# A change to a kernel

A Trainium2 kernel in raw Bass. Each change is traced through the code before it is run; then its result is given, and at the end why.

## The inputs

From the reference program:

~~~python
D_MODEL = 1024
BATCH = 1
SEQ = 512
DEPTH = 1
DEC_BATCH = 8
DEC_SEQ = 4
PAST_LEN = 4096
PAGE_SIZE = 128
SSD_INNER = D_MODEL
SSD_HEADDIM = 64
SSD_HEADS = SSD_INNER // SSD_HEADDIM
SSD_GROUPS = 2
SSD_REP = SSD_HEADS // SSD_GROUPS
SSD_STATE = 128
SSD_CONV = 4
SSD_CONV_DIM = SSD_INNER + 2 * SSD_GROUPS * SSD_STATE
CHUNK = 128
M_HEADS = 4
M_INNER = D_MODEL
M_HEADDIM = M_INNER // M_HEADS
POOL_WINDOWS = (2, 4, 8, 16)
POOL_GROUPS = len(POOL_WINDOWS)
POOL_WIDTH = D_MODEL
POOL_GW = POOL_WIDTH // POOL_GROUPS
POOL_BUF = max(POOL_WINDOWS) - 1
N_BRANCH = 3
N_EGROUPS = 4
EXP_PER_GROUP = 4
N_EXPERTS = N_EGROUPS * EXP_PER_GROUP
TOP_K = 2
D_FF_E = D_MODEL // 4
ALPHA = (2 * DEPTH) ** 0.25
BETA = (8 * DEPTH) ** -0.25
LN_EPS = 1e-5
RMS_EPS = 1e-6
_IN_SIZES = (SSD_INNER, SSD_CONV_DIM, SSD_HEADS,
             M_INNER, M_INNER, M_INNER, M_HEADS, M_HEADS, M_INNER,
             POOL_WIDTH,
             N_BRANCH * D_MODEL)
IN_DIM = sum(_IN_SIZES)
~~~

The reference program's inputs, by name, type and shape:

~~~text
x_prompt: float32 [1, 512, 1024]
x_sample: float32 [8, 4, 1024]
state_ssd: float32 [1, 8, 16, 64, 128]
state_conv: float32 [1, 8, 3, 1536]
state_mlstm_C: float32 [1, 8, 4, 256, 256]
state_mlstm_n: float32 [1, 8, 4, 256]
state_mlstm_m: float32 [1, 8, 4]
state_pool: float32 [1, 8, 15, 1024]
c_prompt: float32 [1, 1024]
c_sample: float32 [8, 1024]
w_ada_mix: float32 [1, 1024, 3072]
b_ada_mix: float32 [1, 3072]
w_in: float32 [1, 1024, 10776]
conv_w: float32 [1, 4, 1536]
conv_b: float32 [1, 1536]
ssd_A_log: float32 [1, 16]
ssd_dt_bias: float32 [1, 16]
ssd_D: float32 [1, 16]
ssd_norm_w: float32 [1, 1024]
mlstm_gate_b: float32 [1, 8]
mlstm_norm_w: float32 [1, 1024]
pool_w: float32 [1, 4, 256, 256]
pool_scale: float32 [1, 1024]
gate_b: float32 [1, 3072]
w_br_ssd: float32 [1, 1024, 1024]
w_br_mlstm: float32 [1, 1024, 1024]
w_br_pool: float32 [1, 1024, 1024]
w_out: float32 [1, 1024, 1024]
ln1_g: float32 [1, 1024]
ln1_b: float32 [1, 1024]
w_ada_ffn: float32 [1, 1024, 3072]
b_ada_ffn: float32 [1, 3072]
w_rt_group: float32 [1, 1024, 4]
b_rt_group: float32 [1, 4]
w_rt_expert: float32 [1, 1024, 16]
b_rt_expert: float32 [1, 16]
w_e_gate: float32 [1, 16, 1024, 256]
w_e_up: float32 [1, 16, 1024, 256]
w_e_down: float32 [1, 16, 256, 1024]
ln2_g: float32 [1, 1024]
ln2_b: float32 [1, 1024]
~~~

## The kernel

This version passes the check below. Parts that the changes do not touch are left out, as marked.

~~~python
from contextlib import ExitStack
import concourse.bass as bass
from concourse import mybir
F32 = mybir.dt.float32
U32 = mybir.dt.uint32
ALU = mybir.AluOpType
ACT = mybir.ActivationFunctionType
AX = mybir.AxisListType
P = 128
D = 1024
KT = D // P
TP, NSEQ, TS = 512, 8, 4
# ... lines 13 to 40 left out
def counts():
    at, groups, accs, g, a = {}, [], {}, 0, 0
    for b, (name, i) in enumerate(ORDER):
        at[name, i] = b
# ... lines 45 to 48 left out
    return at, groups + [g], accs
# ... lines 50 to 52 left out
NE = 16
XB = (2 * NT - 1) // P
NB = NE + XB
NBUF = 3
CST = {}
_at = 0
for _n, _w in (("ident", P), ("one", P), ("mean", P), ("mask", P), ("mask16", P), ("smask", 32), ("smask16", 32),
# ... lines 60 to 71 left out
def program(nc, wstream, xT, cT, cst, vec, wgate, segm, wrt, wexp, ssd0, conv0, caug0, m0, pool0, pool_raw,
            yT, ssd_p, conv_p, cm_p, mm_p, pool_p, ssd_s, conv_s, cm_s, mm_s, pool_s, pool_old,
            slots, u2rows, yrows):
    with ExitStack() as ctx:
        def sb(name, shape):
            return ctx.enter_context(nc.sbuf_tensor(name, shape, F32))
        def sem(name):
            return ctx.enter_context(nc.semaphore(name))
# ... lines 80 to 98 left out
        work = sb("work", [P, 8256])
        PS = ctx.enter_context(nc.psum_tensor("PS", [P, 8, 512], F32))
        def cc(name, rows=P):
            a, w = CST[name]
            return C[0:rows, a:a + w]
        def vv(name, i, n=1):
            a, _ = VEC[name]
            return V[:, a + i:a + i + n]
        ident, one, mean = cc("ident"), cc("one"), cc("mean")
        seqcol = cc("seqcol").rearrange("p (j t) -> p j t", j=NSEQ)
        wg = gs[:, 0, :].rearrange("p (k m) -> p k m", k=KT)
        seg0 = gs[:, 1, :]
        def carve(sizes):
            out, at = [], 0
            for n in sizes:
                out.append(work[:, at:at + n])
                at += n
            return out
        xdt, xw, Es, cbm, Bt, ytok, sT, CTm = carve([1024, 1024, 2048, 256, 256, 1024, 1024, 512])
        xs4 = sb("xs4", [P, 10, 4, 32])
        xs = xs4[:, :, 0, :]
        xsC = sb("xsC", [P, 2, 32])
        Btm = Es[:, 1024:1536].rearrange("p (q n) -> p q n", q=2)
        def s0t(g, j):
            tile, at = (0, j * 512) if g == 0 else (8, j * 512) if j < 4 else (28, (j - 4) * 512)
            return proj[:, tile:min(tile + 8, 32), :].rearrange("p a t -> p (a t)")[:, at:at + 512]
        def s0h(g, q):
            tile, at = ((0, 2048 * q), (8 + 20 * q, 0))[g]
            return proj[:, tile:min(tile + 8, 32), :].rearrange("p a t -> p (a t)")[:, at:at + 2048]
        no_rows = proj[:, 28:30, :].rearrange("p a t -> p (a t)")[:, 0:D]
        SQ = [G[:, i, :] for i in (0, 1, 4, 6)]
        cpad = merged[:].rearrange("p a t -> p (a t)")
        hist = cpad[:, 0:288].rearrange("p (i j k) -> p i j k", i=12, j=NSEQ)
        sx = cpad[:, 512:512 + 12 * 56].rearrange("p (i j k) -> p i j k", i=12, j=NSEQ)
        cin = cpad[:, 1536:1536 + 2 * NT].rearrange("p (b t) -> p b t", b=2)
        tail = cpad[:, 2720:2720 + 12 * 35].rearrange("p (i t) -> p i t", i=12)
        padP = [cpad[:, i * 1054:(i + 1) * 1054].rearrange("p (a t) -> p a t", a=2) for i in range(2)]
        padS = [cpad[:, 2108 + i * 304:2108 + (i + 1) * 304].rearrange("p (a j t) -> p a j t", a=2, j=NSEQ) for i in range(2)]
        phist = cpad[:, 3392:4352].rearrange("p (i j t) -> p i j t", i=8, j=NSEQ)
        upt = proj[:, 20:28, :]
        vaug_, kw, Em, qs, CT_, kwm_, caug_ = carve([1028, 1024, 512, 1024, 2056, 512, 2056])
        vaug = vaug_.rearrange("p (h v) -> p h v", h=4)
        CT = CT_.rearrange("p (h k v) -> p h k v", h=4, k=2)
        caug = caug_.rearrange("p (b j v) -> p b j v", b=2, j=4)
        CB = [caug[:, 0], caug[:, 1]] + [proj[:, a:a + 4, :].rearrange("p a t -> p (a t)")[:, i * 1028:(i + 1) * 1028]
                                         .rearrange("p (j v) -> p j v", j=4) for a in (8, 28) for i in range(2)]
        NCB = len(CB)
        sflat = xs4[:].rearrange("p a r t -> p (a r t)")
        hbuf, hstat = sflat[:, 0:1024], sflat[:, 1024:1088]
        scores = [kwm_[:, 0:256], kwm_[:, 256:512]]
        krep = kw.rearrange("p (i r t) -> p i r t", i=8, r=4)
        vrep = qs.rearrange("p (i r t) -> p i r t", i=8, r=4)
        vs, kws, qm_ = vaug_[:, 0:257], vaug_[:, 257:513], vaug_[:, 513:1025]
        qm = qm_.rearrange("p (k j t) -> p k j t", k=2, j=NSEQ)
        km = Em.rearrange("p (q d) -> p q d", q=2)
        nb, qss, Ems = kwm_[:, 0:257], kwm_[:, 257:321], kwm_[:, 321:353]
        pf = proj[:].rearrange("p a t -> p (a t)")
        rg = ring[:].rearrange("p r f -> p (r f)")
        E3 = [rg[:, 0:6144], pf[:, 0:6144], pf[:, 6144:12288]]
        Y3 = [pf[:, 12288 + i * 1024:12288 + (i + 1) * 1024] for i in range(3)]
# ... lines 159 to 165 stand in the diff
        zeros = ridx[:, 0:NB]
        n_further = ridx[0:1, 48 + XB:49 + XB]
        def row16(h, m=P):
            return ident[0:16, h:h + 1].to_broadcast([16, m])
        def row4(h, m=P):
            return ident[64:68, 64 + h:65 + h].to_broadcast([4, m])
        def acc(p):
            return PS[:, 2 * p:2 * p + 2, 0:HALF]
        def banks(b, n):
            return PS[:, b:b + n, :].rearrange("p b f -> p (b f)")
        def halves(t):
            return t.rearrange("p (h t) -> p h t", h=2)
        w_loaded = [sem(f"w_loaded{i}") for i in range(RING)]
        group_done = sem("group_done")
        acc_free = [sem("acc_free0"), sem("acc_free1")]
        small_loaded, x_loaded, rows_in_loaded = sem("small_loaded"), sem("x_loaded"), sem("rows_in_loaded")
        dve_step, act_step = sem("dve_step"), sem("act_step")
        ada_rows, ada_psum = sem("ada_rows"), sem("ada_psum")
        ada_ready, u_ready, gates_psum, xrow_ready, rabs_ready = (
            sem("ada_ready"), sem("u_ready"), sem("gates_psum"), sem("xrow_ready"), sem("rabs_ready"))
        rexp_ready, rw_ready, rln_ready, cumd_ready, rowexp_ready, rows_ready = (
            sem("rexp_ready"), sem("rw_ready"), sem("rln_ready"), sem("cumd_ready"), sem("rowexp_ready"),
            sem("rows_ready"))
        tok_psum, tok_ready, m_ready = sem("tok_psum"), sem("tok_ready"), sem("m_ready")
        conv_x, conv_tail, conv_in_loaded, conv_pre, conv_silu, z_silu = (
            sem(n) for n in ("conv_x", "conv_tail", "conv_in_loaded", "conv_pre", "conv_silu", "z_silu"))
        ssd_xb, ssd_bc, ssd_bt, ssd_seg, ssd_exp, ssd_w, ssd_yp, ssd_ytok, ssd_st, ssd_stdone, ssd_yTp, ssd_out = (
            sem(n) for n in ("ssd_xb", "ssd_bc", "ssd_bt", "ssd_seg", "ssd_exp", "ssd_w", "ssd_yp", "ssd_ytok",
                             "ssd_st", "ssd_stdone", "ssd_yTp", "ssd_out"))
        ssd_masks, s0_loaded, ssd_upd, ssd_updone = sem("ssd_masks"), sem("s0_loaded"), sem("ssd_upd"), sem("ssd_updone")
        sq_ready, ssq_psum, sd_ready, br_ready, gate_ready, gate_used = (
            sem("sq_ready"), sem("ssq_psum"), sem("sd_ready"), sem("br_ready"), sem("gate_ready"), sem("gate_used"))
        evac_qk, og_ready = sem("evac_qk"), sem("og_ready")
        ml_kv, ml_sc, ml_va, ml_d, ml_exp, ml_w, ml_qs, ml_num, ml_h, ml_sd, ml_hn, ml_hT, ml_out = (
            sem(n) for n in ("ml_kv", "ml_sc", "ml_va", "ml_d", "ml_exp", "ml_w", "ml_qs", "ml_num", "ml_h",
                             "ml_sd", "ml_hn", "ml_hT", "ml_out"))
        ml_st, ml_stdone, ml_upd, ml_updone, ml_rows, ml_rep, ml_inter, ml_nb = (
            sem(n) for n in ("ml_st", "ml_stdone", "ml_upd", "ml_updone", "ml_rows", "ml_rep", "ml_inter", "ml_nb"))
        caug_moved = [sem(f"caug_moved{i}") for i in range(NCB)]
        up_copied, phist_loaded, pool_step, pool_d, evac_pool, xr_loaded, r_ready = (
            sem(n) for n in ("up_copied", "phist_loaded", "pool_step", "pool_d", "evac_pool", "xr_loaded", "r_ready"))
        xs_ready, rep_psum = sem("xs_ready"), sem("rep_psum")
        ln_mu, ln_cen, ln_sq, ln_var, ln_sd, ln_norm, ln_done = (
            sem(n) for n in ("ln_mu", "ln_cen", "ln_sq", "ln_var", "ln_sd", "ln_norm", "ln_done"))
        u2_ready, rt_psum, rt_d, rt_e, rt_dd, rt_e2 = (
            sem(n) for n in ("u2_ready", "rt_psum", "rt_d", "rt_e", "rt_dd", "rt_e2"))
        ohs_ready, cnt_psum, cnt_used, pos_ready, list_zeroed, list_written, list_loaded, u2p, u2r_ready, u2_stored = (
            sem(n) for n in ("ohs_ready", "cnt_psum", "cnt_used", "pos_ready", "list_zeroed", "list_written", "list_loaded", "u2p",
                             "u2r_ready", "u2_stored"))
# ... lines 215 to 222 stand in the diff
            sem(n) for n in ("moe_ready", "moeT_psum", "moeT_ready", "zero_ready", "r2_ready"))
        rows_zeroed, cT_loaded = sem("rows_zeroed"), sem("cT_loaded")
        y_out, out_tile, rtT_psum, rtT_ready = sem("y_out"), sem("out_tile"), sem("rtT_psum"), sem("rtT_ready")
        stored = sem("stored")
        block = ctx.enter_context(nc.Block())
        @block.sync
        def _(sp):
            sp.dma_start(cTs[:], cT).then_inc(cT_loaded, 16)
            for i in range(RING):
                sp.dma_start(ring[:, i, :], wstream[i]).then_inc(w_loaded[i], 16)
                if i == 0:
                    sp.dma_start(C[:], cst).then_inc(small_loaded, 16)
                    sp.dma_start(V[:], vec).then_inc(small_loaded, 16)
            for b in range(RING, NBLOCKS):
                sp.wait_ge(group_done, GROUPS[b - RING + 1])
                sp.dma_start(ring[:, b % RING, :], wstream[b]).then_inc(w_loaded[b % RING], 16)
            sp.wait_ge(group_done, GROUPS[NBLOCKS])
            def expert_block(b, it=None):
                i = b % NBUF
                if b < NE:
                    src = wexp[b] if it is None else wexp[bass.ds(it * NBUF + b, 1)].rearrange("o p c -> (o p) c")
                else:
                    e = sp.value_load(ridx[0:1, 48 + b - NE:49 + b - NE], min_val=0, max_val=NE - 1)
                    src = wexp[bass.ds(e, 1)].rearrange("o p c -> (o p) c")
                sp.dma_start(E3[i], src).then_inc(e_loaded[i], 16)
            def result_block(b, it=None):
                v = b + 1
                sp.wait_ge(y_ready, v if it is None else it * NBUF + v)
                dst = yrows.rearrange("(p b) d -> p b d", b=NB)
                dst = dst[:, b, :] if it is None else dst[:, bass.ds(it * NBUF + b, 1), :].rearrange("p o d -> p (o d)")
                sp.dma_start(dst, Y3[b % NBUF]).then_inc(y_stored[b % NBUF], 16)
            expert_block(0)
            sp.wait_ge(ln_done, KT)
            for b in range(1, NBUF):
                expert_block(b)
            turns = (NE - NBUF) // NBUF
            with sp.Fori(0, turns) as it:
                for b in range(NBUF, 2 * NBUF):
                    sp.wait_ge(y_psum, it * NBUF + (b - NBUF + 1))
                    expert_block(b, it)
                    result_block(b - NBUF, it)
            for b in range((turns + 1) * NBUF, NE):
                sp.wait_ge(y_psum, b - NBUF + 1)
                expert_block(b)
                result_block(b - NBUF)
            for b in range(NE - NBUF, NE):
                result_block(b)
            sp.wait_ge(pos_ready, 1)
            further = sp.value_load(n_further, min_val=0, max_val=XB)
            with sp.If(further > 0):
                for b in range(NE, NB):
                    if b >= NE + NBUF:
                        sp.wait_ge(y_psum, b - NBUF + 1)
                    expert_block(b)
                    if b >= NE + NBUF:
                        result_block(b - NBUF)
                for b in range(NB - NBUF, NB):
                    result_block(b)
            for i in range(0, KT, 2):
                sp.wait_ge(ln_done, KT + i + 2)
# ... lines 283 to 285 left out
        def _(pool):
# ... lines 287 to 399 left out
            def rows_block(b):
                if b >= NBUF:
                    pool.wait_ge(xt_psum, b - NBUF + 1)
# ... lines 403 to 421 left out
        def _(pe):
            mm = nc.tensor.matmul
# ... lines 424 to 427 left out
            def dense_part(name, i, rhs, mi, first, last_):
                b, a = AT[name, i], ACCS[name, i]
                if first == 0:
                    wait_block(b)
                    pe.wait_ge(acc_free[mi], a // 2 + 1)
                for kt in range(first, last_):
                    for h in range(2):
                        last = mm(acc(mi)[:, h, :], wblk(b % RING, kt, mi), rhs[:, kt, h * HALF:(h + 1) * HALF],
# ... lines 436 to 449 left out
            def ada_block(n):
# ... lines 451 to 454 left out
                for r in range(2):
                    for j in range(4):
                        kt = 2 * j + r
                        last = mm(PS[32 * j:32 * j + 32, 4 + n % 2, 0:256], cTs[:, kt, :],
# ... lines 459 to 461 left out
            def ada_fold(n):
                pe.wait_ge(ada_rows, n + 1)
                pe.wait_ge(small_loaded, 32)
                for m in range(2):
                    last = mm(PS[:, 7, (2 * n + m) * 9:(2 * n + m + 1) * 9], arow[:, n % 2, m * P:(m + 1) * P], cc("fold")[:, 0:9],
# ... lines 467 to 476 left out
            for h in range(2):
                for kt in range(KT):
                    last = mm(PS[0:68, 4 + h, 0:HALF], wg[:, kt, :], uT[:, kt, h * HALF:(h + 1) * HALF],
# ... lines 480 to 486 left out
            for c, (t0, L) in enumerate(CHUNKS):
                for i, (g, r0, n) in enumerate(((6, 0, 16), (2, 0, 16), (3, 0, 16), (4, 0, 16),
                                                (1, 64, 4), (5, 64, 4), (0, 64, 4), (6, 64, 4))):
                    bank, col = (6, c * 64 + 16 * i) if i < 4 else (7, c * 16 + 4 * (i - 4))
                    nc.tensor.transpose(PS[0:L, bank, col:col + n], G[r0:r0 + n, g, t0:t0 + L],
                                        ident[r0:r0 + n, r0:r0 + n])
            mm(PS[:, 6, 320:512], one[0:16, :], G[0:16, 1, 0:192], start=True, stop=True)
            mm(PS[:, 7, 80:128], one[64:68, :], G[64:68, 2, 0:48], start=True, stop=True).then_inc(tok_psum, 1)
            for i in range(4, 6):
                if i == 5:
                    pe.wait_ge(tok_ready, 3)
                    mm(PS[:, 6, 0:80], cc("rep", 32), tg[0:32, 4, :], start=True, stop=True).then_inc(rep_psum, 1)
# ... lines 499 to 504 left out
            def ssd_in(s):
# ... lines 506 to 510 left out
                for i in range(4):
                    nc.tensor.transpose(PS[:, 4, i * P:(i + 1) * P], proj[:, 4 * g + i, cols], ident)
                nc.tensor.transpose(PS[:, 5, 0:P], proj[:, 8 + g, cols], ident)
                mm(PS[:, 5, 256:256 + P], proj[:, 8 + g, cols], proj[:, 10 + g, cols],
                   start=True, stop=True).then_inc(ssd_xb, 1)
            def ssd_rows(s):
# ... lines 517 to 520 left out
                for h in range(8):
                    last = mm(banks(6, 2)[:, h * P:(h + 1) * P], row16(8 * g + h), G[0:16, 2, cols],
                              start=True, stop=True)
                last.then_inc(ssd_bc, 1)
            def ssd_mid(s):
# ... lines 526 to 528 left out
                for h in range(8 * g, 8 * g + 8):
                    last = mm(PS[:, 4, (h - 8 * g) * 64:(h - 8 * g + 1) * 64], Es[:, h * P:(h + 1) * P],
                              xdt[:, h * 64:(h + 1) * 64], start=True, stop=True)
                if c:
                    last = mm(PS[:, 7, :], proj[:, 10 + g, cols], sT[:, g * 512:(g + 1) * 512],
# ... lines 534 to 536 left out
                mm(PS[:, 5, :], Bt[:, g * P:(g + 1) * P], xw[:, g * 512:(g + 1) * 512],
                   start=True, stop=True).then_inc(ssd_st, 1)
            def ssd_back(s):
                _, g = STEPS[s]
                pe.wait_ge(ssd_ytok, s + 1)
                for i in range(4):
                    last = nc.tensor.transpose(PS[:, 6, i * P:(i + 1) * P],
                                               ytok[:, (4 * g + i) * P:(4 * g + i + 1) * P], ident)
                last.then_inc(ssd_yTp, 1)
            def pool_linear(n0, n1):
# ... lines 547 to 549 left out
                for n in range(n0, n1):
# ... lines 551 to 553 left out
                    for k in range(2):
                        for h in range(2):
                            last = mm(acc(n % 2)[:, h, :], ring[:, b0 % RING, (g * 2 + k) * 256 + m * P:(g * 2 + k) * 256 + m * P + P],
# ... lines 557 to 587 left out
            for i in range(8):
                nc.tensor.transpose(banks(4, 2)[:, i * P:(i + 1) * P], four(i), ident)
            pe.wait_ge(ssd_out, NS)
            for g in range(2):
                nc.tensor.transpose(PS[:, 6, g * P:(g + 1) * P], four(8 + g), ident)
            for g in range(2):
                last = mm(PS[0:L, 6, 256 + g * L:256 + (g + 1) * L], xs[:, 8 + g, :], xsC[:, g, :],
                          start=True, stop=True)
            last.then_inc(ssd_xb, 1)
            for h in range(16):
                last = mm(PS[0:L, 7, h * L:(h + 1) * L], row16(h, L), G[0:16, 2, cols], start=True, stop=True)
# ... lines 599 to 601 left out
            for h in range(16):
                mm(banks(4, 2)[0:L, h * 64:(h + 1) * 64], Es[0:L, h * L:(h + 1) * L], xdt[0:L, h * 64:(h + 1) * 64],
# ... lines 604 to 607 left out
            for g in range(2):
                for q in range(2):
                    for r in range(4):
                        j = 4 * q + r
                        last = mm(PS[32 * r:32 * r + 32, 6 + g, :], CTm[:, (g * NSEQ + j) * 32:(g * NSEQ + j) * 32 + 32],
# ... lines 613 to 616 left out
            for i in range(8):
                last = mm(PS[:, 4, i * L:(i + 1) * L], ytok[:, i * P:(i + 1) * P], cc("fold"), start=True, stop=True)
# ... lines 619 to 621 left out
            def sample_update(n):
# ... lines 623 to 625 left out
                for r in range(4):
                    last = mm(PS[:, 4 + r, :], Btm[32 * r:32 * r + 32, q, g * P:(g + 1) * P],
# ... lines 628 to 638 left out
            for kt in range(KT):
                pe.wait_ge(sq_ready, kt + 1)
                for h in range(2):
                    last = mm(PS[:, 4 + h, 0:HALF], mean, SQ[kt % 4][:, h * HALF:(h + 1) * HALF], start=kt == 0, stop=kt == KT - 1)
# ... lines 643 to 662 left out
            def ml_front(s):
# ... lines 664 to 668 left out
                for i in range(4):
                    nc.tensor.transpose(PS[:, 4, i * P:(i + 1) * P], proj[:, qkv_tile(8 + 4 * g + i), cols], ident)
                for i in range(4):
                    last = nc.tensor.transpose(PS[:, 5, i * P:(i + 1) * P], proj[:, qkv_tile(16 + 4 * g + i), cols], ident)
                last.then_inc(ml_kv, 1)
                for r in range(2):
                    for j in range(2):
                        last = mm(PS[:, 7, (2 * r + j) * P:(2 * r + j + 1) * P], row4(2 * g + j),
                                  G[64:68, 3 + 2 * r, cols], start=True, stop=True)
                last.then_inc(ml_rows, 1)
            def ml_scores(s):
# ... lines 680 to 683 left out
                for j in range(2):
                    for k in range(2):
                        t = 2 * (2 * g + j) + k
                        last = mm(PS[:, 6, j * P:(j + 1) * P], proj[:, qkv_tile(8 + t), cols], proj[:, t, cols],
                                  start=k == 0, stop=k == 1)
                last.then_inc(ml_sc, 1)
            def ml_mid(s):
# ... lines 691 to 694 left out
                for j in range(2):
                    h = 2 * g + j
                    last = mm(PS[:, 4 + j, 0:257], Em[:, h * P:(h + 1) * P], vaug[:, h, :], start=True, stop=c == 0)
                    if c:
                        for k in range(2):
                            last = mm(PS[:, 4 + j, 0:257], qs[:, (2 * h + k) * P:(2 * h + k + 1) * P], CT[:, h, k, :],
                                      start=False, stop=k == 1)
                last.then_inc(ml_num, 1)
            def ml_states(s, j):
                h = 2 * STEPS[s][1] + j
                for k in range(2):
                    if j:
                        pe.wait_ge(ml_upd, 4 * s + k + 1)
                    mm(PS[:, 6 + k, 0:257], kw[:, h * 256 + k * P:h * 256 + (k + 1) * P], vaug[:, h, :],
                       start=True, stop=True).then_inc(ml_st, 1)
            def ml_back(s):
# ... lines 711 to 713 left out
                for i in range(4):
                    last = nc.tensor.transpose(PS[:, 6, i * P:(i + 1) * P],
                                               hbuf[:, (4 * g + i) * P:(4 * g + i + 1) * P], ident)
# ... lines 717 to 732 left out
            def sample_head(h):
# ... lines 734 to 737 left out
                for k in range(2):
                    nc.tensor.transpose(PS[:, 4, k * P:(k + 1) * P], krep[:, 2 * h + k].rearrange("p r t -> p (r t)"), ident)
                for k in range(2):
                    last = nc.tensor.transpose(PS[:, 6, k * P:(k + 1) * P], vrep[:, 2 * h + k].rearrange("p r t -> p (r t)"), ident)
                last.then_inc(ml_kv, 1)
                mm(PS[0:L, 5, L:2 * L], row4(h, L), G[64:68, 3, cols], start=True, stop=True)
                mm(PS[:, 5, 2 * L:3 * L], row4(h), G[64:68, 5, cols], start=True, stop=True)
                for k in range(2):
                    last = mm(PS[0:L, 5, 0:L], krep[:, 2 * h + k, 0, :], proj[:, 2 * h + k, cols], start=k == 0, stop=k == 1)
# ... lines 747 to 751 left out
                mm(PS[0:L, 4, 0:257], Ems[0:L, :], vs[0:L, :], start=True, stop=False)
                for q in range(4):
                    i, k, jh = 4 * h + q, q // 2, q % 2
                    pe.wait_ge(caug_moved[i % NCB], 32 * (i // NCB) + 16)
                    for r in range(4):
                        last = mm(PS[32 * r:32 * r + 32, 4, 0:257], qm[:, k, 4 * jh + r, :], CB[i % NCB][:, r, :],
# ... lines 758 to 760 left out
                    for r in range(4):
# ... lines 762 to 764 left out
                        mm(PS[:, 5 + m % 3, 0:257], km[32 * r:32 * r + 32, jh, k * P:(k + 1) * P], vs[32 * r:32 * r + 32, :],
# ... lines 766 to 769 left out
                mm(PS[0:L, 4, 0:257], cc("fold"), nb, start=True, stop=True).then_inc(ml_num, 1)
                fill(HEAD_FILL[2])
                pe.wait_ge(ml_hn, NS + h + 1)
                for k in range(2):
                    last = nc.tensor.transpose(PS[:, 4, k * L:(k + 1) * L], hbuf[0:L, h * 256 + k * P:h * 256 + (k + 1) * P],
                                               ident[0:L, 0:L])
# ... lines 776 to 779 left out
            fill(16 * len(FILL) - filled[0])
            pe.wait_ge(ml_out, NS + 4)
            for i in range(4):
                dense_block("br1", i, proj[:, 0:8, :])
            pe.wait_ge(gate_used, 24)
            def mean_tile(n, kt, src):
                pe.wait_ge(r_ready, KT * n + kt + 1)
                for h in range(2):
                    last = mm(PS[:, 4 + h, 0:HALF], mean, src[:, kt, h * HALF:(h + 1) * HALF], start=kt == 0, stop=kt == KT - 1)
                if kt == KT - 1:
                    last.then_inc(ln_mu, 1)
            def variance(n, sq):
                for kt in range(KT):
                    pe.wait_ge(ln_sq, KT * n + kt + 1)
                    for h in range(2):
                        last = mm(PS[:, 6 + h, 0:HALF], mean, sq[:, kt, h * HALF:(h + 1) * HALF], start=kt == 0, stop=kt == KT - 1)
                last.then_inc(ln_var, 1)
            for i in range(4):
                dense_block("out", i, merged)
                if i:
                    mean_tile(0, 2 * i - 2, proj)
                    mean_tile(0, 2 * i - 1, proj)
            mean_tile(0, 6, proj)
            mean_tile(0, 7, proj)
            variance(0, proj[:, 16:24, :])
            for kt in range(KT):
                pe.wait_ge(u2_ready, kt + 1)
                for h in range(2):
                    last = mm(PS[0:20, 4 + h, 0:HALF], wr[:, kt, :], uT[:, kt, h * HALF:(h + 1) * HALF],
                              start=kt == 0, stop=kt == KT - 1)
            last.then_inc(rtT_psum, 1)
            pe.wait_ge(rtT_ready, 1)
            for c, (t0, L) in enumerate(CHUNKS):
                last = nc.tensor.transpose(PS[0:L, 4, c * 20:(c + 1) * 20], gs[0:20, 0, t0:t0 + L], ident[0:20, 0:20])
            last.then_inc(rt_psum, 1)
            for c, (t0, L) in enumerate(CHUNKS):
                b = 2 * (c % 2)
                if c >= 2:
                    pe.wait_ge(u2r_ready, c - 1)
                for kt in range(KT):
                    last = nc.tensor.transpose(banks(b, 2)[0:L, kt * P:(kt + 1) * P], uT[:, kt, t0:t0 + L], ident)
                last.then_inc(u2p, 1)
            pe.wait_ge(ohs_ready, 1)
            for c, (t0, L) in enumerate(CHUNKS):
                for k in range(c + 1):
                    mm(PS[0:L, 4, c * NE:(c + 1) * NE], (one if k < c else cc("mask"))[:, 0:L], rt[:, k, 96:112],
                       start=k == 0, stop=k == c)
            for k in range(5):
                last = mm(PS[:, 4, 80:96], one, rt[:, k, 96:112], start=k == 0, stop=k == 4)
            last.then_inc(cnt_psum, 1)
            def at(b, it):
                return b if it is None else it * NBUF + b
            def rows_T(b, it=None):
                pe.wait_ge(x_got[b % NBUF], 16 * (b // NBUF + 1) if it is None else it * 16 + 16 * (b // NBUF + 1))
                if b:
                    pe.wait_ge(xt_ready, at(b, it))
                for kt in range(KT):
                    last = nc.tensor.transpose(banks(0, 2)[:, kt * P:(kt + 1) * P], X3[b % NBUF][:, kt * P:(kt + 1) * P], ident)
                last.then_inc(xt_psum, 1)
            def gate_up(b, it=None):
                pe.wait_ge(e_loaded[b % NBUF], 16 * (b // NBUF + 1) if it is None else it * 16 + 16 * (b // NBUF + 1))
# ... lines 841 to 864 stand in the diff
            def step(b, it=None, first=False, last=False):
                if not last:
                    rows_T(b + 1, it)
# ... lines 868 to 874 stand in the diff
                step(first, first=True)
                with pe.Fori(0, turns) as it:
                    for b in range(first + 1, first + 1 + NBUF):
                        step(b, it)
                for b in range(first + 1 + turns * NBUF, last):
                    step(b, last=b == last - 1)
                down(last - 1)
            pe.wait_ge(cnt_used, 1)
            pe.wait_ge(pos_ready, 1)
            further = pe.value_load(n_further, min_val=0, max_val=XB)
            run_blocks(0, NE)
            with pe.If(further > 0):
                run_blocks(NE, NB)
            for c, (t0, L) in enumerate(CHUNKS):
                b = 2 * (c % 2)
                pe.wait_ge(moe_ready, c + 1)
                if c >= 2:
                    pe.wait_ge(moeT_ready, c - 1)
                for kt in range(KT):
                    last = nc.tensor.transpose(banks(b, 2)[:, kt * P:kt * P + L], BK[c][0][0:L, kt * P:(kt + 1) * P],
                                               ident[0:L, 0:L])
                last.then_inc(moeT_psum, 1)
            for kt in range(KT):
                mean_tile(1, kt, merged)
            variance(1, proj[:, 20:28, :])
        @block.scalar
        def _(act):
            made = {}
            def do(ins, s=act_step, n=1):
                ins.then_inc(s, 1)
                made[s] = made.get(s, 0) + 1
                act.wait_ge(s, made[s])
            for s in acc_free:
                act.sem_inc(s, 1)
            def evac_half(name, n, dst):
                act.wait_ge(group_done, done(name, n // 2, n % 2))
                nc.scalar.copy(halves(proj[:, dst, :]), acc(n % 2)).then_inc(acc_free[n % 2], 1)
            def evacuated(name, i, s, n):
                for x in acc_free:
                    act.wait_ge(x, ACCS[name, i] // 2 + 2)
                act.sem_inc(s, n)
            def ada_copy(n):
                act.wait_ge(group_done, done("ada", n))
                if n >= 2:
                    act.wait_ge(ada_psum, n - 1)
                nc.scalar.copy(arow[:, n % 2, :], PS[:, 4 + n % 2, 0:256]).then_inc(ada_rows, 1)
            for n in range(N_ADA_FIRST):
                ada_copy(n)
            act.wait_ge(gates_psum, 1)
            act.wait_ge(small_loaded, 32)
            do(nc.scalar.activation(halves(G[0:68, 0, :]), PS[0:68, 4:6, 0:HALF], ACT.Identity,
                                    bias=vv("row_bias", 0)[0:68]), xrow_ready)
            do(nc.scalar.activation(exl[0:16, 0, 0:1], vv("a_log", 0)[0:16], ACT.Exp))
            act.wait_ge(rabs_ready, 1)
            do(nc.scalar.activation(G[0:68, 1, :], G[0:68, 1, :], ACT.Exp, scale=-1.0), rexp_ready)
            act.wait_ge(rw_ready, 1)
            do(nc.scalar.activation(G[0:68, 5, :], G[0:68, 2, :], ACT.Ln), rln_ready)
            def z_tiles(first, last):
                for i in range(first, last):
                    act.wait_ge(group_done, done("z", i // 2, i % 2))
                    nc.scalar.activation(halves(proj[:, 12 + i, :]), acc(i % 2), ACT.Silu).then_inc(z_silu, 1)
                    act.wait_ge(z_silu, i + 1)
                    act.sem_inc(acc_free[i % 2], 1)
            z_tiles(0, 4)
            def row_exponentials():
                act.wait_ge(cumd_ready, 1)
                do(nc.scalar.activation(G[0:16, 3, :], G[0:16, 2, :], ACT.Exp))
                do(nc.scalar.activation(G[0:16, 4, :], G[0:16, 4, :], ACT.Exp))
# ... lines 943 to 1128 left out
            def block_step(b, it=None):
                i = b % NBUF
                v = b + 1 if it is None else it * NBUF + (b + 1)
                act.wait_ge(xt_psum, v)
                nc.scalar.copy(XT3[i], banks(0, 2).rearrange("p (k s) -> p k s", k=KT)).then_inc(xt_ready, 1)
                act.wait_ge(gu_psum, v)
                nc.scalar.activation(H3[i], PS[:, 2, 0:256], ACT.Silu).then_inc(sg_ready, 1)
            def run_blocks(first, last):
                turns = (last - first) // NBUF
                with act.Fori(0, turns) as it:
                    for b in range(first, first + NBUF):
                        block_step(b, it)
                for b in range(first + turns * NBUF, last):
# ... lines 1142 to 1153 left out
        def _(dve):
# ... lines 1155 to 1227 left out
            for k, (n, s0, w) in enumerate(((4, 0, P), (NSEQ, 4, TS))):
                ex = segs(G[:, 3, :], r16)[k][:, :, w - 1:w].rearrange("p s o -> p o s")
                do(v.tensor_tensor(dg16[:, :, s0:s0 + n], bc(ex, [16, 16, n]),
                                   bc(ident[r16, 0:16].unsqueeze(2), [16, 16, n]), ALU.mult))
                wp = segs(G[:, 5, :], r4)[k][:, :, w - 1:w].rearrange("p s o -> p o s")
                do(v.tensor_tensor(dg4[:, :, s0:s0 + n], bc(wp, [4, 4, n]),
                                   bc(ident[r4, 64:68].unsqueeze(2), [4, 4, n]), ALU.mult))
# ... lines 1235 to 1570 left out
                do(v.tensor_tensor(dst, rank, bc(mn, [P, 5, 4]), ALU.is_equal))
            one_hot(R(0, 4), R(20, 21), R(24, 28), R(21, 22), R(28, 32))
            do(v.tensor_tensor(R(24, 28), R(0, 4), bc(R(20, 21), [P, 5, 4]), ALU.subtract), rt_d)
            dve.wait_ge(rt_e, 1)
            do(v.tensor_reduce(R(22, 23), R(24, 28), AX.X, ALU.add))
            do(v.reciprocal(R(22, 23), R(22, 23)))
            g4 = R(32, 48).rearrange("p c (g j) -> p c g j", g=4)
            do(v.tensor_tensor(g4, R(4, 20).rearrange("p c (g j) -> p c g j", g=4),
                               bc(R(28, 32).unsqueeze(3), [P, 5, 4, 4]), ALU.mult))
            do(v.tensor_reduce(R(48, 52), R(32, 48).rearrange("p c (g j) -> p c j g", g=4), AX.X, ALU.add))
            one_hot(R(48, 52), R(20, 21), R(24, 28), R(21, 22), R(52, 56))
            do(v.tensor_scalar(R(24, 28), R(52, 56), -BIG, None, ALU.mult))
            do(v.tensor_tensor(R(48, 52), R(48, 52), R(24, 28), ALU.add))
            one_hot(R(48, 52), R(23, 24), R(24, 28), R(21, 22), R(56, 60))
            do(v.tensor_tensor(R(60, 61), R(23, 24), R(20, 21), ALU.subtract), rt_dd)
            dve.wait_ge(rt_e2, 1)
            do(v.tensor_scalar(R(61, 62), R(60, 61), 1.0, None, ALU.add))
            do(v.reciprocal(R(61, 62), R(61, 62)))
            do(v.tensor_tensor(R(61, 62), R(61, 62), R(22, 23), ALU.mult))
            do(v.tensor_tensor(R(62, 63), R(61, 62), R(60, 61), ALU.mult))
            g44 = lambda a: R(a, a + 16).rearrange("p c (g j) -> p c g j", g=4)
            for a, o in ((64, 52), (80, 56)):
                do(v.tensor_tensor(g44(a), bc(R(28, 32).unsqueeze(3), [P, 5, 4, 4]), bc(R(o, o + 4).unsqueeze(2), [P, 5, 4, 4]),
                                   ALU.mult))
            do(v.tensor_tensor(R(96, 112), R(64, 80), R(80, 96), ALU.add))
            do(v.memset(rt[32:64, 4, 96:112], 0.0))
            do(v.memset(rt[64:P, 4, 96:112], 0.0), ohs_ready)
            tot, xtra, offs, dbase = (route[:, 16 * i:16 * i + 16] for i in range(4))
            dve.wait_ge(cnt_psum, 1)
            do(v.tensor_copy(tot, PS[:, 4, 80:96]))
            do(v.memset(rt[:, 4, 112:128], 0.0))
            do(v.tensor_copy(rt[:, 0:4, 112:128], PS[:, 4, 0:64].rearrange("p (c e) -> p c e", c=4)))
            do(v.tensor_copy(rt[0:32, 4, 112:128], PS[0:32, 4, 64:80]), cnt_used)
            do(v.tensor_scalar(xtra, tot, P + 0.5, None, ALU.is_gt))
            for j in (2, 3, 4):
                do(v.scalar_tensor_tensor(xtra, tot, j * P + 0.5, xtra, ALU.is_gt, ALU.add))
            do(v.tensor_tensor_scan(offs, one[:, 0:NE], xtra, 0.0, ALU.mult, ALU.add))
            do(v.scalar_tensor_tensor(dbase, offs, NE - 1.0, xtra, ALU.add, ALU.subtract))
            do(v.tensor_tensor(dbase, dbase, cc("eid"), ALU.subtract))
            cnt, tmp = R(112, 128), R(128, 144)
            J = R(144, 160)
            do(v.tensor_scalar(J, cnt, P + 0.5, None, ALU.is_gt))
            do(v.tensor_tensor(tmp, J, bc(dbase.unsqueeze(1), [P, 5, NE]), ALU.mult))
            for j in (2, 3, 4):
                do(v.scalar_tensor_tensor(J, cnt, j * P + 0.5, J, ALU.is_gt, ALU.add))
            do(v.scalar_tensor_tensor(tmp, J, 1.0 - NB * P, tmp, ALU.mult, ALU.add))
            do(v.scalar_tensor_tensor(tmp, cnt, float(NB), tmp, ALU.mult, ALU.add))
            do(v.tensor_tensor(tmp, tmp, bc(cc("eid").unsqueeze(1), [P, 5, NE]), ALU.add))
            for k, a in enumerate((64, 80)):
                do(v.tensor_tensor(cnt, R(a, a + 16), tmp, ALU.mult))
                do(v.tensor_reduce(route[:, 80 + 5 * k:85 + 5 * k].unsqueeze(2), cnt, AX.X, ALU.add))
            do(v.tensor_scalar(route[:, 80:90], route[:, 80:90], -float(NB), None, ALU.add))
            do(v.tensor_copy(ridx[:, 24:34], route[:, 80:90]))
            do(v.tensor_copy(ridx[:, 40:45], cc("tok")))
            xbt = G[:, 0, 0:XB * NE].rearrange("p (b e) -> p b e", b=XB)
            do(v.tensor_tensor(xbt, bc(offs.unsqueeze(1), [P, XB, NE]), bc(cc("xb").unsqueeze(2), [P, XB, NE]), ALU.is_le))
            do(v.tensor_reduce(route[:, 96:96 + XB].unsqueeze(2), xbt, AX.X, ALU.add))
            do(v.tensor_scalar(route[:, 96:96 + XB], route[:, 96:96 + XB], NE - 1.0, None, ALU.min))
            do(v.tensor_copy(ridx[:, 48:48 + XB], route[:, 96:96 + XB]))
            do(v.tensor_copy(n_further, offs[0:1, NE - 1:NE]), pos_ready)
            def hidden(b, it=None):
# ... lines 1632 to 1641 stand in the diff
                if b >= NBUF:
                    k = 16 * (b // NBUF)
                    dve.wait_ge(y_stored[i], k if it is None else it * 16 + k)
                v.tensor_copy(Y3[i], banks(4, 2)).then_inc(y_ready, 1)
            def step(b, it=None, first=False):
# ... lines 1647 to 1653 stand in the diff
                for b in range(first, first + peel):
                    step(b, first=b == first)
                with dve.Fori(0, turns) as it:
                    for b in range(first + peel, first + peel + NBUF):
                        step(b, it)
                for b in range(first + peel + turns * NBUF, last):
                    step(b)
                result(last - 1)
            further = dve.value_load(n_further, min_val=0, max_val=XB)
            run_blocks(0, NE)
            with dve.If(further > 0):
                run_blocks(NE, NB)
            for c, (t0, L) in enumerate(CHUNKS):
                dve.wait_ge(back_got[c], 32)
                a, b = BK[c][0][0:L, :], BK[c][1][0:L, :]
                do(v.tensor_scalar(a, a, rt[0:L, c, 61:62], None, ALU.mult))
                do(v.scalar_tensor_tensor(a, b, rt[0:L, c, 62:63], a, ALU.mult, ALU.add), moe_ready)
            dve.wait_ge(moeT_ready, 5)
            for i in range(KT):
                t = uT[:, i, :]
                do(v.tensor_scalar(t[:, 0:TP], t[:, 0:TP], adaF[:, 16 + i, 0:1], None, ALU.mult))
                do(v.tensor_tensor(seq(t), seq(t), per_seq(adaF, 16 + i), ALU.mult))
                do(v.scalar_tensor_tensor(merged[:, i, :], merged[:, i, :], ALPHA, t, ALU.mult, ALU.add), r_ready)
            layer_norm(1, merged[:])
INS = ("wstream", "xT", "cT", "cst", "vec", "wgate", "segm", "wrt", "wexp", "ssd0", "conv0", "caug0", "m0", "pool0", "pool_raw")
OUTS = (("yT", (P, KT, NT)), ("ssd_p", (P, 1024)), ("conv_p", (P, 12, 3)), ("cm_p", (P, 2056)), ("mm_p", (4, 1)),
        ("pool_p", (P, 8, 15)), ("ssd_s", (2, P, 4096)), ("conv_s", (P, 12, 32)), ("cm_s", (16, P, 4, 257)),
        ("mm_s", (4, 32)), ("pool_s", (P, 8, 32)),
        ("pool_old", (NSEQ, 11 * D)))
def constants(np):
    c = np.zeros((P, NCST), np.float32)
    def put(name, a):
        s, w = CST[name]
        a = np.asarray(a, np.float32)
        c[:a.shape[0], s:s + w] = a.reshape(a.shape[0], w)
    i = np.arange(P)
    put("ident", np.eye(P))
    put("one", np.ones((P, P)))
    put("mean", np.full((P, P), 1.0 / D))
    mask = (i[:, None] <= i[None, :]) * 1.0
    put("mask", mask)
    put("mask16", mask / 16)
    q = np.arange(32)
    sm = ((q[:, None] <= q[None, :]) & (q[:, None] // TS == q[None, :] // TS)) * 1.0
    put("smask", sm)
    put("smask16", sm / 16)
    own = (q[:, None] // TS == np.arange(NSEQ)[None, :]) * 1.0
    put("tokseq", own)
    put("seqcol", np.broadcast_to(own.T.reshape(1, -1), (P, NSEQ * 32)))
    put("rank", np.broadcast_to(np.arange(4) - 4.0, (P, 4)))
    inv = np.stack([1.0 / np.minimum(np.arange(16) + 1, 2 << g) for g in range(4)])
    put("invcnt", np.broadcast_to(inv.reshape(1, -1), (P, 64)))
    put("eid", np.broadcast_to(np.arange(NE), (P, NE)))
    put("xb", np.broadcast_to(np.arange(XB), (P, XB)))
    put("tok", np.arange(P)[:, None] + P * np.arange(5)[None, :])
    put("eps", np.broadcast_to(np.array([1e-5, 1e-6]), (P, 2)))
    put("fold", i[:, None] % 32 == np.arange(32)[None, :])
    put("rep", (i[0:32, None] == i[None, :] % 32) * 1.0)
    put("jmask", i[:, None] % 32 // TS == 4 * np.arange(2)[None, :] + i[:, None] // 32)
    seg = np.ones((P, NT), np.float32)
    seg[:, [0, 128, 256, 384] + [TP + TS * j for j in range(NSEQ)]] = 0.0
# ... lines 1715 to 1803 left out
~~~

## The check

Each version is built for the chip and then run in the instruction-level simulator with its race detector on. The run must end, and the outputs must be finite and agree with the reference within bounds. A version can fail by a data race, a semaphore race, a deadlock, NaN or inf, wrong values, a read of memory that it has not written, or a refusal by the build. The simulator fills memory that was never written with NaN and refuses most reads of bytes that still belong to an earlier tile. The race detector takes semaphore waits and drains, with what follows from them, as order. Queue order serves between TensorE's matmuls and transposes, except in the row-tile case below; on another engine it does not order a compute instruction's write after an earlier compute instruction's read, whatever the distance. It also counts as data races, when nothing orders them, two engines on one PSUM bank and 32-partition quadrant, reads included; two matmuls from different row tiles of one tiling mode into one bank and quadrant; and two Pool instructions in which different Q7 cores both read or both write the same 16 partitions, the cores being counted from each operand's start partition. A wait on an engine's compute instruction covers its earlier compute instructions. Most reads of SBUF or PSUM bytes last written under another tensor's name are refused, padding included.

## Change 1, to the kernel above

~~~diff
--- before.py
+++ after.py
@@ -159,7 +159,6 @@
         X3 = [work[:, i * 1024:(i + 1) * 1024] for i in range(3)]
         XT3 = [work[:, (3 + i) * 1024:(4 + i) * 1024].rearrange("p (k s) -> p k s", k=KT) for i in range(3)]
         H3 = [work[:, 6144 + i * 256:6400 + i * 256] for i in range(3)]
-        HT3 = [work[:, 6912 + i * 256:7168 + i * 256] for i in range(3)]
         arow = work[:, 4352:4352 + 512].rearrange("p (i c) -> p i c", i=2)
         u2r = [work[:, i * 1024:(i + 1) * 1024] for i in range(5)]
         BK = [[pf[:, (2 * c + k) * 1024:(2 * c + k + 1) * 1024] for k in range(2)] for c in range(5)]
@@ -215,8 +214,8 @@
         e_loaded = [sem(f"e_loaded{i}") for i in range(NBUF)]
         x_got = [sem(f"x_got{i}") for i in range(NBUF)]
         y_stored = [sem(f"y_stored{i}") for i in range(NBUF)]
-        xt_psum, xt_ready, gu_psum, sg_ready, h_ready, h_psum, hT_ready, y_psum, y_ready = (
-            sem(n) for n in ("xt_psum", "xt_ready", "gu_psum", "sg_ready", "h_ready", "h_psum", "hT_ready", "y_psum",
+        xt_psum, xt_ready, gu_psum, sg_ready, h_ready, y_psum, y_ready = (
+            sem(n) for n in ("xt_psum", "xt_ready", "gu_psum", "sg_ready", "h_ready", "y_psum",
                              "y_ready"))
         back_got = [sem(f"back_got{c}") for c in range(len(CHUNKS))]
         moe_ready, moeT_psum, moeT_ready, zero_ready, r2_ready = (
@@ -841,24 +840,18 @@
                 pe.wait_ge(xt_ready, at(b + 1, it))
                 if b:
                     pe.wait_ge(h_ready, at(b, it))
-                for kt in range(KT):
-                    last = mm(PS[:, 2, :], XT3[b % NBUF][:, kt, :], E3[b % NBUF][:, kt * 512:(kt + 1) * 512],
-                              start=kt == 0, stop=kt == KT - 1)
+                for m in range(4):
+                    for kt in range(KT):
+                        last = mm(PS[:, 2, m * P:(m + 1) * P], E3[b % NBUF][:, kt * 512 + m * P:kt * 512 + (m + 1) * P],
+                                  XT3[b % NBUF][:, kt, :], start=kt == 0, stop=kt == KT - 1)
                 last.then_inc(gu_psum, 1)
-            def hidden_T(b, it=None):
+            def down(b, it=None):
                 pe.wait_ge(h_ready, at(b + 1, it))
-                if b:
-                    pe.wait_ge(hT_ready, at(b, it))
-                for f in range(2):
-                    last = nc.tensor.transpose(PS[:, 3, f * P:(f + 1) * P], H3[b % NBUF][:, f * P:(f + 1) * P], ident)
-                last.then_inc(h_psum, 1)
-            def down(b, it=None):
-                pe.wait_ge(hT_ready, at(b + 1, it))
                 if b:
                     pe.wait_ge(y_ready, at(b, it))
                 for n in range(2):
                     for f in range(2):
-                        last = mm(PS[:, 4 + n, :], HT3[b % NBUF][:, f * P:(f + 1) * P],
+                        last = mm(PS[:, 4 + n, :], H3[b % NBUF][:, f * P:(f + 1) * P],
                                   E3[b % NBUF][:, 4096 + f * 1024 + n * 512:4096 + f * 1024 + (n + 1) * 512],
                                   start=f == 0, stop=f == 1)
                 last.then_inc(y_psum, 1)
@@ -868,7 +861,6 @@
                 gate_up(b, it)
                 if not first:
                     down(b - 1, it)
-                hidden_T(b, it)
             def run_blocks(first, last):
                 turns = (last - first - 2) // NBUF
                 rows_T(first)
@@ -1632,10 +1624,6 @@
                 i, v_ = b % NBUF, (b + 1 if it is None else it * NBUF + (b + 1))
                 dve.wait_ge(sg_ready, v_)
                 v.tensor_tensor(H3[i], H3[i], PS[:, 2, 256:512], ALU.mult).then_inc(h_ready, 1)
-            def hidden_back(b, it=None):
-                i, v_ = b % NBUF, (b + 1 if it is None else it * NBUF + (b + 1))
-                dve.wait_ge(h_psum, v_)
-                v.tensor_copy(HT3[i], PS[:, 3, 0:256]).then_inc(hT_ready, 1)
             def result(b, it=None):
                 i, v_ = b % NBUF, (b + 1 if it is None else it * NBUF + (b + 1))
                 dve.wait_ge(y_psum, v_)
@@ -1647,7 +1635,6 @@
                 hidden(b, it)
                 if not first:
                     result(b - 1, it)
-                hidden_back(b, it)
             def run_blocks(first, last):
                 peel = 1 if first else 1 + NBUF
                 turns = (last - first - peel) // NBUF
~~~

### Trace

1. Hunks in order.
 - Hunk 1 drops `HT3`, work columns 6912 to 7680.
 - Hunk 2 drops semaphores `h_psum` and `hT_ready`.
 - Hunk 3 swaps the operands of `gate_up`: four groups m = 0..3 of 128 columns in bank 2, with E3 stationary and XT3 moving. It deletes `hidden_T` (bank 3). `down` now waits on `h_ready` and reads `H3`.
 - Hunk 4 drops the call `hidden_T(b, it)` in the PE step.
 - Hunk 5 drops `hidden_back` on the Vector engine.
 - Hunk 6 drops its call in the Vector step.

2. Are the values in `gate_up` right? A matmul gives lhsT.T @ rhs. Group m multiplies `E3[..][:, kt*512+m*P : kt*512+(m+1)*P]` (128 inputs x 128 features) with `XT3[..][:, kt, :]` (128 inputs x 128 tokens). The result is features on partitions and tokens on columns. Columns 0:256 hold gate features 0..255 as two blocks, and 256:512 hold the up features in the same layout. Silu goes to `H3[i]` from 0:256, then `H3 * PS[:, 2, 256:512]` pairs gate feature with up feature. `H3[:, f*P:(f+1)*P]` is (features of block f) x tokens, which is what `HT3` held. The E3 slice in `down`, `4096 + f*1024 + n*512`, is features of block f x outputs. The shapes and meaning agree.

3. Do four groups in one bank disturb each other? Each group has start at kt = 0 and stop at kt = 7, and finishes before the next begins. The Trainium skill's PSUM page says that the first matmul's flag clears written bits over the bank, not data. Group 1's start clears group 0's bits, but group 0 gets no further add. Matmuls land in issue order. All 512 columns are written before `last.then_inc(gu_psum, 1)`, so values hold.

4. Bank 2 reuse. `gate_up(b)` waits `h_ready >= b`, so `hidden(b-1)` has read 256:512, and through `sg_ready` the ScalarE has read 0:256. In the PE loop b is 1, 2, 3, so `if b:` is always true there. Block 0 is outside the loop. This holds.

5. H3 now lives until `down(b)`. Who overwrites slot b%3? ScalarE's Silu of block b+3 does, after `gu_psum >= b+4`. On PE, `down(b)` is in step b+1, before `gate_up(b+3)` in step b+3. The increment of that later matmul covers `down(b)`. With b = 0: down(0) in step 1, gate_up(3) in step 3. The slot is free in time.

6. Removed waits. `down(b)` formerly waited `hT_ready >= b+1`, raised by `hidden_back(b)`, which stood last in the Vector step: hidden(b), result(b-1), hidden_back(b). That wait therefore also covered result(b-1). The new wait `h_ready >= b+1` is raised by hidden(b), which precedes result(b-1). Does the explicit wait carry the order for banks 4 and 5? The lines are:
 `if b: pe.wait_ge(y_ready, at(b, it))`.
 Here b is the Python argument, not the running block number.

7. Walk the PE run with first = 0, last = 16: turns = (16-0-2)//3 = 4. Step 0 does gate_up(0). The loop has b in 1, 2, 3 with it = 0..3, and each step calls `down(b - 1, it)`, so the arguments are 0, 1, 2.
 - it = 0, b = 1: down(0), no `y_ready` wait. This is block 0, with no earlier result to protect.
 - it = 0, b = 2: down(1) waits y_ready >= 1. b = 3: down(2) waits y_ready >= 2.
 - it = 1, b = 1: down(0, 1) is block 3. `if b:` is false when the program is built, so no `y_ready` wait is emitted. It waits only `h_ready >= at(1, 1)` = 4, then writes banks 4 and 5.
 - it = 2 and 3 do the same for blocks 6 and 9.

8. Is result(2) finished when down(3) writes? result(2) is `v.tensor_copy(Y3[i], banks(4, 2)).then_inc(y_ready, 1)`, reading banks 4 and 5 as down(2) left them. Vector step 3 (peeled, since peel = 4) issues hidden(3), which raises h_ready to 4, and then result(2). Reaching 4 says nothing about result(2), which also has to wait on `y_psum >= 3` and `y_stored`. Formerly hT_ready >= 4 came after result(2).

9. Can another wait in PE's step for block 4 supply the order?
 - rows_T(5): `x_got[2]`, and `xt_ready >= 5`. The printed Pool wait is `xt_psum >= b - NBUF + 1`, with no y_ready. ScalarE's copy of block 4 waits `xt_psum`, and its earlier Silu waits `gu_psum`. Neither touches y_ready.
 - gate_up(4): `e_loaded[1]`, whose load on SP follows `y_psum >= 2`. In SP order the preceding `result_block(0)` waited y_ready >= 1. That gives result(0) only. The further `xt_ready >= 5` and `h_ready >= 4` repeat the above.
 - No wait reaches y_ready >= 3. The loop is per engine, and no printed line makes it a barrier. The rest of the Pool code is left out; the printed part shows nothing of y_ready.

10. The conflict is therefore PE writing banks 4 and 5, all quadrants, against VectorE reading them, unordered. The 32 matmuls of gate_up(4) may hide it in time, but that is not order, and result(2) may be held by `y_stored[2]` in later turns. It is both a read/write race on the same bytes and the bank collision that the skill's PSUM page warns of.

11. Remaining places. After the loop, down(12) to down(15) have nonzero arguments and wait y_ready. The further blocks start at 16, so `if b:` holds there. The E3 slots are still guarded by `y_psum`, whose down follows gate_up. Bank 3 has no leftover user in the block stage. Every `h_ready` wait has its increment, and the deleted semaphores have no printed user, so no hang appears.

12. Weighing: the arithmetic, layouts and H3 lifetime hold. The fault met first is down(3) overwriting banks 4 and 5 with result(2) unordered, since the dropped `hT_ready` wait was the only order in turns 1 to 3. The race detector goes by waits, so it should report this whatever the timing. The forecast is a data race.

Verdict before the run: it fails with a data race (chance of passing: 5 in 100).

### Result

The version failed with a data race.

~~~text
PsumBankConflict: PSUM bank conflict (core 0): PE WRITE(PS) and the earlier DVE READ(PS) both use PSUM bank 4, partitions 0-31, and nothing orders them: the earlier instruction is DVE instruction #897 and engine PE is only synchronized with DVE instructions through #896.
Prior Instruction I-8472 : DVE TensorCopy wait:S[y_psum]>=3 out=[dt.float32@proj_set+14336:[[17408, 128], [1, 1024]]] in=[dt.float32@PS_set+2048:[[4096, 128], [1, 1024]]]  update:S[y_ready]++1
Current Instruction I-4725 :  PE Matmult wait:S[h_ready]>=R[PE_tmp_4689] out=[dt.float32@PS_set+2048:[[4096, 128], [1, 512]]] in=[dt.float32@ring_set+4096:[[8192, 128], [1, 512]], dt.float32@work_set+6144:[[8256, 128], [1, 128]]] start_tensor_calc=True stop_tensor_calc=False tile_size=(128, 128) tile_position=(0, 0) 
~~~

## Trying a fix

Steps 7 and 8 found it. The PE matmul into bank 4 waits only on `h_ready`; the unordered read is DVE #897, the copy with `y_psum` >= 3, result(2). A repair can emit `y_ready` >= 3 for down(0, 1); in `down`, `if b:` suppresses it, the only such slip printed.

~~~diff
--- before.py
+++ after.py
@@ -848,5 +848,5 @@
             def down(b, it=None):
                 pe.wait_ge(h_ready, at(b + 1, it))
-                if b:
+                if b or it is not None:
                     pe.wait_ge(y_ready, at(b, it))
                 for n in range(2):
~~~

In turn `it`, down(0, it) now waits for `y_ready` >= 3 * it, so blocks 3, 6 and 9 follow result(2), result(5) and result(8). In turn 0 the count is 0 and passes at once. Vector raises 3 after `y_psum` >= 3, which down(2) has already given, so no cycle appears. The PE arguments of `rows_T` and `gate_up` in the loop are never 0. The remaining risk is a hidden fault in left-out lines, which looks small. Chance of passing: 93 in 100.

The patched version passed the check.

The run confirms that the emitted `y_ready` wait closes the reported fault and that no other fault shows in the check; the patched version was not run on a chip. The patch cures the fault: blocks 3, 6 and 9 get the order they lacked. It gives up only the unsafe overlap of their down matmuls with the preceding result copy, plus a wait for 0 in turn 0. The change stands whole.

## Why change 1 failed

The deciding rule, from the message and the check, is that two engines on one bank and quadrant need an order. The skill's PSUM page makes overlapping accesses a hardware error with wrong data. In the passing kernel the `hT_ready` wait gave that order, because `hidden_back` followed `result` in the Vector step. A chip is exposed too, though gate_up(4) in between may often hide the overlap (not run).

The trace in hindsight. The forecast was right. Steps 7 and 8 decided it.

Step 8 is false in "also has to wait on `y_psum >= 3` and `y_stored`". For result(2), `if b >= NBUF` is false, and the message prints only `S[y_psum]>=3`.

Step 10 is false in "result(2) may be held by `y_stored[2]` in later turns". Later turns hold result(5) and result(8), and those do wait on it.

Step 9 left open the Pool code that is not printed. The message settles that no such path orders the pair, and the patched version passed once the wait was emitted.

To carry over. When a change drops a semaphore wait in a loop traced once, list what that wait covered besides its own data. Then check that a remaining wait under `if b:` is really emitted for the loop's first argument, which stands for later blocks too.
